# A change to a kernel

A Trainium2 kernel in Tile for eight cores. Each change is traced through the code before it is run; then its result is given, and at the end why.

## The inputs

From the reference program:

~~~python
D_MODEL = 2048
BATCH = 1
SEQ = 256
DEPTH = 1
CTX_LEN = 256
GRID_W = 64
Q_BLOCK = 128
ROPE_THETA = 10000.0
EPS = 1e-6
ADA_CHUNKS = 6
A_HEADS = 16
A_KV_HEADS = 4
A_HEAD_DIM = 128
B_HEADS = 8
B_HEAD_DIM = 64
B_V_DIM = 2 * B_HEAD_DIM
A_Q = A_HEADS * A_HEAD_DIM
A_KV = A_KV_HEADS * A_HEAD_DIM
B_QK = B_HEADS * 2 * B_HEAD_DIM
B_V = B_HEADS * B_V_DIM
KV_WIDTH = 2 * A_KV + B_QK + B_V
IN_WIDTH = KV_WIDTH + A_Q + B_QK + 2 * D_MODEL
D_FF = -(-8 * D_MODEL // (3 * 256)) * 256
kernel_name = "hybrid_gqa_diffattn_prefix_dit_block"
_drawn_inputs = setup_float32
def setup_float32(seed: int = 0) -> dict:
    key = jax.random.key(0)
    ks = jax.random.split(key, 24)
    f32 = jnp.float32
    L = DEPTH
    def w(k, shape, fan_in, s=1.0):
        return jax.random.normal(k, shape, f32) * (s * fan_in ** -0.5)
    def gain(k, shape):
        return 1.0 + 0.05 * jax.random.normal(k, shape, f32)
    return {
        'x': jax.random.normal(ks[0], (BATCH, SEQ, D_MODEL), f32),
        'c': jax.random.normal(ks[1], (BATCH, D_MODEL), f32),
        'ctx': jax.random.normal(ks[2], (BATCH, CTX_LEN, D_MODEL), f32),
        'c_ctx': jax.random.normal(ks[3], (D_MODEL,), f32),
        'w_ada': w(ks[4], (L, D_MODEL, ADA_CHUNKS * D_MODEL), D_MODEL, 0.5),
        'b_ada': 0.02 * jax.random.normal(ks[5], (L, ADA_CHUNKS * D_MODEL), f32),
        'norm1_g': gain(ks[6], (L, D_MODEL)),
        'w_in': w(ks[7], (L, D_MODEL, IN_WIDTH), D_MODEL),
        'q_norm_a': gain(ks[8], (L, A_HEAD_DIM)),
        'k_norm_a': gain(ks[9], (L, A_HEAD_DIM)),
        'q_norm_b': gain(ks[10], (L, B_HEAD_DIM)),
        'k_norm_b': gain(ks[11], (L, B_HEAD_DIM)),
        'lam_q1': 0.1 * jax.random.normal(ks[12], (L, B_HEAD_DIM), f32),
        'lam_k1': 0.1 * jax.random.normal(ks[13], (L, B_HEAD_DIM), f32),
        'lam_q2': 0.1 * jax.random.normal(ks[14], (L, B_HEAD_DIM), f32),
        'lam_k2': 0.1 * jax.random.normal(ks[15], (L, B_HEAD_DIM), f32),
        'subln_g': gain(ks[16], (L, B_V_DIM)),
        'w_br_a': w(ks[17], (L, A_Q, D_MODEL), A_Q),
        'w_br_b': w(ks[18], (L, B_V, D_MODEL), B_V),
        'w_out': w(ks[19], (L, D_MODEL, D_MODEL), D_MODEL),
        'norm2_g': gain(ks[20], (L, D_MODEL)),
        'w_ff_gate': w(ks[21], (L, D_MODEL, D_FF), D_MODEL),
        'w_ff_up': w(ks[22], (L, D_MODEL, D_FF), D_MODEL),
        'w_ff_down': w(ks[23], (L, D_FF, D_MODEL), D_FF),
    }
def setup_float32(seed=0):
    import zlib
    import numpy as np
    out = dict(_drawn_inputs(seed))
    spreads = {}
    factors = {'norm1_g': 8.0,
     'q_norm_a': 8.0,
     'k_norm_a': 8.0,
     'q_norm_b': 8.0,
     'k_norm_b': 8.0,
     'lam_q1': 8.0,
     'lam_k1': 4.166,
     'lam_q2': 64.0,
     'lam_k2': 8.0,
     'subln_g': 7.505,
     'norm2_g': 3.681}
    for name, (base, spread) in spreads.items():
        noise = np.random.default_rng([zlib.crc32(name.encode()), seed]).standard_normal(out[name].shape)
        drawn = base * np.exp(spread * noise) if base else spread * noise
        out[name] = __import__('jax').numpy.asarray(drawn.astype(out[name].dtype))
    for name, factor in factors.items():
        out[name] = (out[name] * factor).astype(out[name].dtype)
    return out
def setup_inputs():
    return {k: jnp.asarray(v).astype(jnp.bfloat16) for k, v in setup_float32(0).items()}
~~~

## The kernel

This version passes the check below. Parts that the changes do not touch are left out, as marked.

~~~python
import math
import numpy as np
import ml_dtypes
import concourse.bass as bass
from concourse import mybir
BF = mybir.dt.bfloat16
F32 = mybir.dt.float32
F16 = mybir.dt.float16
AF = mybir.ActivationFunctionType
ALU = mybir.AluOpType
AX = mybir.AxisListType
C8 = ("core_a", "core_b", "hbm")
EPS = 1e-6
GROUPS = [list(range(8))]
LIMIT = 4
def input_shard_spec():
    return {
        "ctx": (None, C8, None),
        "w_br_a": (None, None, C8),
        "w_br_b": (None, None, C8),
        "w_out": (None, None, C8),
        "w_ff_gate": (None, None, C8),
        "w_ff_up": (None, None, C8),
        "w_ff_down": (None, C8, None),
    }
def _rope_tables():
    def ang(hd):
        nf = hd // 4
        freqs = (10000.0 ** (-np.arange(nf, dtype=np.float32) / nf)).astype(np.float32)
        row = np.repeat(np.arange(4, dtype=np.float32), 64)
        col = np.tile(np.arange(64, dtype=np.float32), 4)
        return np.concatenate([row[:, None] * freqs, col[:, None] * freqs], axis=-1)
    a, b = ang(128), ang(64)
    t = np.concatenate([np.cos(a), np.sin(a), np.cos(b), np.sin(b)], axis=-1).astype(np.float16)
    return np.ascontiguousarray(t.reshape(2, 128, 192).transpose(1, 0, 2))
def kernel(tc, ins, outs):
    nc = tc.nc
    V, A, P, T, S = nc.vector, nc.scalar, nc.gpsimd, nc.tensor, nc.sync
    SYNC = mybir.DependencyInfo(mybir.DependencyClass.Sync, mybir.DependencyReason.DATA)
    NOSYNC = mybir.DependencyInfo(mybir.DependencyClass.NoSync, mybir.DependencyReason.DATA)
    hist = []
    def wd(dst, src):
        d = S.dma_start(out=dst, in_=src)
        if len(hist) >= 8:
            tc.add_manual_dep(d.ins, hist[-LIMIT].ins.name, SYNC, reason="bound the loads in flight")
        hist.append(d)
        return d
# ... lines 48 to 51 left out
    with tc.sbuf_pool(name="cst", bufs=1) as cst, \
# ... lines 53 to 56 left out
        def bank(name="pb"):
            return psp.tile([128, 512], F32, tag="b", name=name)
        def bankp(name="pp"):
            return ppp.tile([128, 512], F32, tag="p", name=name)
        def bankb(name="pbb"):
            return psp.tile([128, 1024], BF, tag="b", name=name)
        def bankbp(name="ppb"):
            return ppp.tile([128, 1024], BF, tag="p", name=name)
        def bankh(name="pbh"):
            return psp.tile([128, 1024], F16, tag="b", name=name)
        def slot():
            return ring.tile([128, 4096], BF, tag="w", name="w")
        g1 = cst.tile([128, 8, 2, 2, 2], F32, name="g1")
        gg = cst.tile([128, 8, 2], F32, name="gg")
        bufA = cst.tile([128, 4144], BF, name="bufA")
        bufO = cst.tile([128, 8, 256], BF, name="bufO")
        bufB = cst.tile([128, 2, 8, 256], BF, name="bufB")
        hbuf = cst.tile([128, 8192], BF, name="hbuf")
        hT = hbuf[:, 0:4096].bitcast(F16).rearrange("p (k n) -> p k n", k=16)
        hcT = hbuf[:, 4096:8192].bitcast(F16).rearrange("p (k n) -> p k n", k=16)
        cg = bufA[:, 0:4096].bitcast(F16).rearrange("p (r k n) -> p r k n", r=8, k=16)
        xg = bufB[:].rearrange("p j r n -> p (j r n)").bitcast(F16).rearrange("p (r k n) -> p r k n", r=8, k=16)
        kvg = bufB[:].rearrange("p j r n -> p (j r n)").bitcast(F16).rearrange("p (r n) -> p r n", r=8)
        with tc.collective(replica_groups=GROUPS, shared_outs=[g1[:], gg[:], bufA[:], bufB[:], bufO[:]], sems=16) as cc:
            sem = list(cc.sems)
            def send(dst, src, pat="R p f -> S p R f", form="repeat", s=None):
                s = sem.pop(0) if s is None else s
                inc = cc.remote_dma_broadcast_einops(dst, src, remote_sem=s, **{form: pat})
                return lambda **k: cc.wait_inc(s, inc, acquire=[dst], **k)
            def bcast(*a, block=False, **k):
                send(*a, **k)(block_collective=block)
            sv = cst.tile([128, 128], BF, name="sv")
            tgb = cst.tile([128, 1024], F32, name="tgb")
# ... lines 90 to 92 left out
            sq2 = cst.tile([128, 2, 256], F32, name="sq2")
            sqb = cst.tile([128, 2, 256], BF, name="sqb")
            onec = cst.tile([128, 1], BF, name="onec")
            xst = sq2[:].rearrange("p j n -> p (j n)").bitcast(F16).rearrange("p (i k n) -> p i k n", i=2, k=16)
            scr = cst.tile([128, 2, 384], F32, name="scr")
            act = scr[:].rearrange("p t n -> p (t n)").bitcast(BF).rearrange("p (k n) -> p k n", k=6)
            TA = cst.tile([128, 2, 2, 2, 128], F32, name="TA")
            wl = TA[:].rearrange("p a b c d -> p (a b c d)").bitcast(BF).rearrange("p (k g c) -> p k g c", k=16, g=2)
            ident = cst.tile([128, 128], BF, name="ident")
            identh = cst.tile([128, 128], F16, name="identh")
            grp = cst.tile([128, 128], F32, name="grp")
            mhalf = cst.tile([128, 16], F32, name="mhalf")
            ones = cst.tile([128, 128], F32, name="ones")
            rope = scr[:].rearrange("p t n -> p (t n)")[:, 0:192].bitcast(F16).rearrange("p (t n) -> p t n", t=2)
            gv = cst.tile([1, 896], BF, name="gv")
            gq = cst.tile([128, 384], F32, name="gq")
            sg = cst.tile([128, 128], F32, name="sg")
            onesb = cst.tile([1, 128], BF, name="onesb")
            svT = cst.tile([128, 62], F32, name="svT")
            n1g = svT[:, 32:48]
            th = cst.tile([128, 32], F32, name="th")
            sc = cst.tile([128, 16, 2], F16, name="sc")
            A1 = cst.tile([128, 8, 2, 2], F32, name="A1")
            m1 = cst.tile([128, 2, 2, 2], F32, name="m1")
            xo = cst.tile([128, 2, 256], BF, name="xo")
            def warm(n, bk=bankp):
                pw_ = bk("warm")
                for _ in range(n):
                    T.matmul(pw_[:], identh[:], xst[:].rearrange("p i k n -> p (i k n)")[:, 0:512], start=True, stop=True)
# ... lines 122 to 125 left out
            def load_ada(ch, step=4):
                w = slot()[:, 0:4096].rearrange("p (k c) -> p k c", k=16)
                for k in range(0, 16, step):
                    wd(w[:, k:k + step, :], wada[:, k:k + step, bass.ds(pid * 256 + 2048 * ch, 256)])
                return w
# ... lines 131 to 136 left out
            def ada_mv(w, ch, out2):
                for j in range(2):
                    pm = bank("pm")
                    for k in range(16):
                        T.matmul(pm[:, 0:2], w[:, k, 128 * j:128 * j + 128], sc[:, k, :], start=(k == 0), stop=(k == 15))
                    e_ = V.tensor_scalar(out=out2[j], in0=pm[:, 0:2], scalar1=svT[:, 50 + 6 * j + ch:51 + 6 * j + ch], scalar2=None, op0=ALU.add)
                    m1_done.append(e_)
            win = ins["w_in"][0].rearrange("(k p) c -> p k c", p=128)
            SEGB = ((0, 128, 1024, "u"), (128, 128, 2048, "u"), (256, 128, 5120, "u"))
            SEGA = ((0, 256, 3072, "q"), (256, 128, 0, "h"))
            GT = (6144, 8192)
            def coff(base, kind):
                if kind == "q":
                    return pid * 256 + base
                if kind == "h":
                    return (pid >> 1) * 128 + (pid & 1) * 512 + base
                return pid * 128 + base
            wB, wA = {}, {}
            def load_wi(segs, dst, width, parts, kk):
                ds = []
                for k0, n in parts:
                    w = slot()[:, 0:n * width].rearrange("p (k c) -> p k c", k=n)
                    for a in range(0, n, kk):
                        m = min(kk, n - a)
                        for o, w_, base, kind in segs:
                            ds.append(wd(w[:, a:a + m, o:o + w_], win[:, k0 + a:k0 + a + m, bass.ds(coff(base, kind), w_)]))
                    for k in range(n):
                        dst[k0 + k] = w[:, k, :]
                return ds
            EN = mybir.EngineType
            with tc.manual_schedule(engines={EN.PE, EN.DVE, EN.Activation, EN.Pool, EN.SP}):
# ... lines 168 to 170 left out
                V.memset(onec[:], 1.0)
                A.dma_start(out=sv[0:16, :], in_=ins["c"][0].rearrange("(k p) -> k p", p=128))
                A.dma_start(out=sv[16:32, :], in_=ins["c_ctx"][:].rearrange("(k p) -> k p", p=128))
                A.dma_start(out=ident[:], in_=ident_d[:])
                A.dma_start(out=xc[:, 1, :], in_=ins["ctx"][0].rearrange("n (q d) -> (n q) d", q=4))
                A.activation(th[:, 0:1], mhalf[:, 0:1], AF.Tanh)
                P.dma_start(out=grp[:], in_=grp_d[:])
                P.dma_start(out=sv[32:48, :], in_=ins["norm1_g"][0].rearrange("(k p) -> k p", p=128))
                for nm, o, w_ in (('q_norm_a', 0, 128), ('k_norm_a', 128, 128), ('q_norm_b', 256, 64), ('k_norm_b', 320, 64), ('subln_g', 768, 128), ('lam_q1', 512, 64), ('lam_k1', 576, 64)):
                    P.dma_start(out=gv[:, o:o + w_], in_=ins[nm][:, :])
                V.tensor_copy(identh[:], ident[:])
                pv = bankb()
                T.transpose(pv[:, 0:32], sv[0:32, :], ident[0:32, 0:32])
                V.tensor_copy(svT[:, 0:32], pv[:, 0:32])
                A.activation(th[:], svT[:, 0:32], AF.Tanh, scale=0.5)
                ssq = cst.tile([128, 2], F32, name="ssq")
                jk = hbuf[:, 0:1024].bitcast(F32)
                jk2 = hbuf[:, 1024:2048].bitcast(F32)
                V.scalar_tensor_tensor(out=jk[:, 0:512], in0=xc[:, 0, :], scalar=1.0, in1=xc[:, 0, :], op0=ALU.mult, op1=ALU.mult, accum_out=ssq[:, 0:1])
                A.activation(jk2[:, 0:512], xc[:, 1, :], AF.Square, accum_out=ssq[:, 1:2])
                V.tensor_scalar(out=th[:], in0=th[:], scalar1=0.5, scalar2=0.5, op0=ALU.mult, op1=ALU.add)
                V.tensor_tensor(out=sc[:].rearrange("p k c -> p c k"), in0=th[:].rearrange("p (c k) -> p c k", c=2),
# ... lines 193 to 195 left out
                rsx = cst.tile([128, 2], F32, name="rsx")
                V.tensor_scalar(out=rsx[:], in0=psq[:, 0:2], scalar1=1.0 / 2048, scalar2=EPS, op0=ALU.mult, op1=ALU.add)
                P.tensor_tensor(out=rsx[:], in0=rsx[:], in1=mhalf[:, 0:2], op=ALU.pow)
                V.tensor_scalar(out=xcn[:, 0, :], in0=xc[:, 0, :], scalar1=rsx[:, 0:1], scalar2=None, op0=ALU.mult)
                A.activation(xcn[:, 1, :], xc[:, 1, :], AF.Copy, scale=rsx[:, 1:2])
                for i in range(2):
                    pt = bankh()
# ... lines 203 to 205 left out
                    if i == 0:
                        s0 = sem.pop(0)
                        inc0 = cc.remote_dma_broadcast_einops(xg.rearrange("p r k n -> p r (k n)"), xst[:, 0, :, :].rearrange("p k n -> p (k n)"),
                                                              remote_sem=s0, repeat="R p f -> S p R f")
                        for nm, o, w_ in (('lam_q2', 640, 64), ('lam_k2', 704, 64), ('k_norm_b', 384, 64)):
                            P.dma_start(out=gv[:, o:o + w_], in_=ins[nm][:, :])
                        pv2 = bankb()
                        T.transpose(pv2[:, 0:62], sv[0:62, :], ident[0:62, 0:62])
                        V.tensor_copy(svT[:, 32:62], pv2[:, 32:62])
                for ch in range(2):
                    ada_mv(wa[ch], ch, [m1[:, ch, j, :] for j in range(2)])
                inc0 += cc.remote_dma_broadcast_einops(g1[:].rearrange("p r a b c -> p r (a b c)"), m1[:].rearrange("p a b c -> p (a b c)"),
                                                       remote_sem=s0, repeat="R p f -> S p R f")
                warm(10)
                vpair = V.partition_id() & 6
                apair = A.partition_id() & 6
                dA = load_wi(SEGA, wA, 384, ((0, 8), ), 4)
                wA1 = slot()[:, 0:3072].rearrange("p (k c) -> p k c", k=8)
                for k in range(8):
                    wA[8 + k] = wA1[:, k, :]
                for a in (0, 4):
                    for o, w_, base, kind in SEGA:
                        wd(wA1[:, a:a + 4, o:o + w_], win[:, 8 + a:12 + a, bass.ds(coff(base, kind), w_)])
                    if a == 0:
                        S.dma_start(out=rope, in_=rope_d[:])
                for d in dA[:4]:
                    tc.add_manual_dep(d.ins, m1_done[-1].ins.name, SYNC, reason="the first exchanges go ahead of the loads")
                cc.wait_inc(s0, inc0, acquire=[g1[:], bufB[:]])
                V.scalar_tensor_tensor(out=A1[:], in0=g1[:, :, 1, :, :], scalar=1.0,
                                       in1=n1g.rearrange("p (r j) -> p r j", r=8).unsqueeze(3).to_broadcast([128, 8, 2, 2]),
                                       op0=ALU.add, op1=ALU.mult)
                def modulate(hdst, src, cond):
                    for k in range(16):
                        r, j = k // 2, k % 2
                        sca, shi = A1[:, r, j, cond:cond + 1], g1[:, r, 0, j, cond:cond + 1]
                        dst, s_ = hdst[:, k, :].rearrange("p (r n) -> p r n", r=8), src[:, :, k, :]
                        if k % 3 != 2:
                            last = V.tensor_scalar(out=dst, in0=s_, scalar1=sca, scalar2=shi, op0=ALU.mult, op1=ALU.add)
                        else:
                            lasta = A.activation(dst, s_, AF.Identity, bias=shi, scale=sca)
                    return last, lasta
                mods = modulate(hT, xg, 0)
                wait_c = send(cg.rearrange("p r k n -> p r (k n)"), xst[:, 1, :, :].rearrange("p k n -> p (k n)"))
                tc.add_manual_dep(cc.last_trigger.ins, dA[2].ins.name, SYNC, reason="the first loads go ahead of the exchange of ctx")
                for d in mods:
                    tc.add_manual_dep(cc.last_trigger.ins, d.ins.name, SYNC, reason="the buffer of x is free when ctx has come")
            load_wi(SEGB, wB, 384, ((0, 8), (8, 8)), 4)
            wgt = [slot()[:, 0:4096].rearrange("p (k c) -> p k c", k=16) for _ in range(2)]
            for ab in (0, 1):
                for k in range(0, 16, 4):
                    wd(wgt[ab][:, k:k + 4, :], win[:, k:k + 4, bass.ds(pid * 256 + GT[ab], 256)])
            own = cst.tile([128, 8], F32, name="own")
            S.dma_start(out=own[:], in_=own_d[:].rearrange("a p r -> p a r")[:, bass.ds(pid, 1), :].rearrange("p a r -> p (a r)"))
            wd(xo[:], ins["x"][0].rearrange("(t p) c -> p t c", p=128)[:, :, bass.ds(pid * 256, 256)])
            def wload(src, nk, step):
                w = slot()[:, 0:256 * nk].rearrange("p (k c) -> p k c", k=nk)
                for k in range(0, nk, step):
                    wd(w[:, k:k + step, :], src[0].rearrange("(k p) c -> p k c", p=128)[:, k:k + step, :])
                return w
            wba = wload(ins["w_br_a"], 16, 4)
            wbb = wload(ins["w_br_b"], 8, 4)
            for ch in (2, 3, 4):
                wa[ch] = load_ada(ch)
            wot = wload(ins["w_out"], 16, 2)
            qk = cst.tile([128, 2, 5, 128], F16, name="qk")
            kc = cst.tile([128, 2, 2, 128], F16, name="kc")
            vv = cst.tile([128, 4, 2, 128], BF, name="vv")
            kT = cst.tile([128, 2, 512], F16, name="kT")
            qT = cst.tile([128, 4, 256], F16, name="qT")
            P.memset(qT[:, 2:4, :], 0.0)
            oT = cst.tile([128, 3, 256], BF, name="oT")
            def f_tile(n, name):
                return tmp.tile([128, 384], F32, tag="f", bufs=7, name=name)[:, 0:n]
            def sums(parts, n, width, mid=None):
                sj = tmp.tile([128, 384], F32, tag="sj", bufs=2, name="sj")[:, 0:n * width]
                A.activation(sj, parts, AF.Square, scale=width ** -0.5)
                ms = tmp.tile([128, 4], F32, tag="ms", bufs=4, name="ms")
                V.reduce_sum(ms[:, 0:n], sj.rearrange("p (n w) -> p n w", n=n), axis=AX.X)
                V.tensor_scalar(out=ms[:, 0:n], in0=ms[:, 0:n], scalar1=EPS, scalar2=None, op0=ALU.add)
                rr = tmp.tile([128, 4], F32, tag="rr", bufs=6, name="rr")
                if mid is not None:
                    mid()
                P.tensor_tensor(out=rr[:, 0:n], in0=ms[:, 0:n], in1=mhalf[:, 0:n], op=ALU.pow)
                return rr
            ad = cst.tile([128, 4, 2, 2], F32, name="ad")
            gm = cst.tile([128, 2], F32, name="gm")
            A2 = cst.tile([128, 2], F32, name="A2")
            xso0 = cst.tile([128, 256], BF, name="xso0")
            xso1 = cst.tile([128, 262], BF, name="xso1")
            xso = [xso0[:].rearrange("p (j c) -> p j c", j=2), xso1[:, 0:258].rearrange("p (j c) -> p j c", j=2)]
            xoT = cst.tile([128, 2, 256], BF, name="xoT")
# ... lines 297 to 318 left out
            def amerge(t):
                pba = bank("pba")
                for j in range(2):
                    for r in range(8):
                        for hd in range(2):
                            T.matmul(pba[:, 128 * j:128 * j + 128], wba[:, 2 * r + hd, 128 * j:128 * j + 128], bA[:, t, r, hd, :],
                                     start=(r == 0 and hd == 0), stop=(r == 7 and hd == 1))
                ma = f_tile(256, "ma")
                V.scalar_tensor_tensor(out=ma.rearrange("p (j n) -> p j n", j=2), in0=tg[:, 0, :, 128 * t:128 * t + 128], scalar=1.0,
                                       in1=pba[:, 0:256].rearrange("p (j n) -> p j n", j=2), op0=ALU.add, op1=ALU.mult)
                mas.append(ma)
            def x_cols():
                pxo = bankb("pxo")
                for j in range(2):
                    for t in range(2):
                        T.transpose(pxo[:, 256 * j + 128 * t:256 * j + 128 * t + 128], xo[:, t, 128 * j:128 * j + 128], ident[:])
                A.copy(xoT[:].rearrange("p a b -> p (a b)"), pxo[:, 0:512])
# ... lines 336 to 348 left out
            G = steps()
            done = [0]
            def step():
                c_ = next(G, 9.0)
                done[0] += 1
                return c_
            def fill(us):
                while us > 0:
                    us -= step()
            def fill_to(n):
                while done[0] < n and step() < 9:
                    pass
            class Attn:
                def __init__(self, insts, vidx, bf, bb):
                    self.bf, self.bb = bf, bb
                    self.insts, self.vidx = insts, vidx
                    self.ps, self.nb, self.pr, self.sm, self.rc, self.st = [], [], [], [], {}, {}
                    self.pt, self.po = {}, {}
                def score(self):
                    for qt, inst in self.insts:
                        ps = self.bf("sc")
                        T.matmul(ps[:], qT[:, inst, 128 * qt:128 * qt + 128], kT[:, inst // 2, :], start=True, stop=True)
                        self.ps.append(ps)
                def soft(self, i):
                    nm = tmp.tile([128, 1], F32, tag="nm", bufs=8, name="nm")
                    V.tensor_reduce(out=nm[:], in_=self.ps[i][:], axis=AX.X, op=ALU.max, negate=True)
                    pr = tmp.tile([128, 512], BF, tag="pr", bufs=4, name="pr")
                    sm = tmp.tile([128, 1], F32, tag="sm", bufs=8, name="sm")
                    A.activation(pr[:], self.ps[i][:], AF.Exp, bias=nm[:], accum_out=sm[:])
                    self.pr.append(pr)
                    self.sm.append(sm)
                def recip(self, i):
                    rc = tmp.tile([128, 1], F32, tag="rc", bufs=8, name="rc")
                    V.reciprocal(rc[:], self.sm[i][:])
                    self.rc[i] = rc
                def trans(self, i):
                    self.pt[i] = self.bb("pT")
                    for m in range(4):
                        T.transpose(self.pt[i][:, m * 128:m * 128 + 128], self.pr[i][:, 128 * m:128 * m + 128], ident[:])
                def copy(self, i, eng):
                    st = tmp.tile([128, 512], BF, tag="st", bufs=4, name="st")
                    (V.tensor_copy if eng is V else A.copy)(st[:], self.pt[i][:, 0:512])
                    self.st[i] = st
                def out(self, i):
                    self.po[i] = self.bf("po")
                    for m in range(4):
                        T.matmul(self.po[i][:, 0:128], self.st[i][:, m * 128:m * 128 + 128], vv[:, m, self.vidx, :], start=(m == 0), stop=(m == 3))
            with tc.manual_schedule(engines={EN.PE, EN.DVE, EN.Activation, EN.Pool}):
                pA = [bank("pa") for _ in range(2)]
                pCA = [bank("pca") for _ in range(2)]
                def proj_A(k0, lat):
                    h_, pb, c0 = (hT, pA, 0) if lat else (hcT, pCA, 256)
                    for k in range(k0, k0 + 4):
                        for rt in range(2):
                            T.matmul(pb[rt][:, 0:384 - c0], h_[:, k, 128 * rt:128 * rt + 128], wA[k][:, c0:384], start=(k == 0), stop=(k == 15))
# ... lines 404 to 407 left out
                for o, w_, s_ in ((0, 128, 128 ** -0.5), (128, 128, 1.0), (256, 64, 64 ** -0.5), (320, 64, 1.0)):
                    V.tensor_scalar(out=gq[:, o:o + w_], in0=pgv[0][:, o:o + w_], scalar1=s_, scalar2=None, op0=ALU.mult)
                A.activation(sg[:], pgv[1][:, 256:384], AF.Copy, scale=0.8)
                T.matmul(pgv[1][:, 384:385], gv[:, 128:256], onesb[:, 0:1], start=True, stop=True)
                T.matmul(pgv[1][:, 385:386], gv[:, 320:448], onesb[:, 0:1], start=True, stop=True)
                TB = cst.tile([128, 2, 2, 2, 64], F32, name="TB")
                wait_c()
                modulate(hcT, cg, 1)
                def tables(tb, half, base, segs, rts=(0, 1)):
                    for rt in rts:
                        cosv, sinv = rope[:, rt, base:base + half], rope[:, rt, base + half:base + 2 * half]
                        for i, o in segs:
                            g_ = gq[:, o:o + 2 * half]
                            V.tensor_tensor(out=tb[:, rt, 0, i, :].rearrange("p (h d) -> p h d", h=2), in0=cosv.unsqueeze(1).to_broadcast([128, 2, half]),
                                            in1=g_.rearrange("p (h d) -> p h d", h=2), op=ALU.mult)
                            V.scalar_tensor_tensor(out=tb[:, rt, 1, i, 0:half], in0=sinv, scalar=-1.0, in1=g_[:, half:2 * half], op0=ALU.mult, op1=ALU.mult)
                            V.tensor_tensor(out=tb[:, rt, 1, i, half:2 * half], in0=sinv, in1=g_[:, 0:half], op=ALU.mult)
                tables(TA, 64, 0, ((0, 0), (1, 128)))
                lv = tmp.tile([128, 384], F32, tag="f", bufs=7, name="lv")[:, 0:256].rearrange("p (a b) -> p a b", a=4)
                V.tensor_copy(lv[:].rearrange("p a b -> p (a b)"), pgv[1][:, 0:256])
                gk = cst.tile([128, 2], F32, name="gk")
                V.tensor_copy(gk[:], pgv[1][:, 384:386])
                lp = tmp.tile([128, 384], F32, tag="f", bufs=7, name="lp")[:, 0:128].rearrange("p (a b) -> p a b", a=2)
                V.tensor_tensor(out=lp[:], in0=lv[:, 0:4:2, :], in1=lv[:, 1:4:2, :], op=ALU.mult)
                ls = cst.tile([128, 2], F32, name="ls")
                V.reduce_sum(ls[:], lp[:], axis=AX.X)
                A.activation(ls[:], ls[:], AF.Exp)
                nlam = cst.tile([128, 1], F32, name="nlam")
                V.tensor_tensor(out=nlam[:], in0=ls[:, 1:2], in1=ls[:, 0:1], op=ALU.subtract)
                V.tensor_scalar(out=nlam[:], in0=nlam[:], scalar1=-0.2, scalar2=None, op0=ALU.add)
                proj_A(4, 1)
                warm(4)
                for k0, lat in ((0, 0), (4, 0), (8, 1), (8, 0), (12, 1), (12, 0)):
                    proj_A(k0, lat)
                kvx = cst.tile([128, 4, 128], F16, name="kvx")
                for rt in range(2):
                    A.copy(kvx[:, 2 + rt, :], pA[rt][:, 256:384])
                for rt in range(2):
                    V.tensor_copy(kvx[:, rt, :], pCA[rt][:, 0:128])
                wait_kv = send(kvg, kvx[:].rearrange("p m d -> p (m d)"))
                msa = cst.tile([128, 8], F32, name="msa")
                rra = cst.tile([128, 8], F32, name="rra")
                def rope_A(x_, rts, tb_, shape):
                    t1a = f_tile(256, "t1a").rearrange("p (u d) -> p u d", u=2)
                    t2a = f_tile(256, "t2a").rearrange("p (u d) -> p u d", u=2)
                    V.tensor_tensor(out=t1a, in0=x_[0], in1=tb_(0, 0, 128), op=ALU.mult)
                    for h in range(2):
                        lo, hi = 64 * h, 64 * h + 64
                        V.tensor_tensor(out=t2a[:, :, lo:hi], in0=x_[1 + h], in1=tb_(1, lo, hi), op=ALU.mult)
                    x3 = f_tile(256, "x3").rearrange("p (u d) -> p u d", u=2)
                    V.tensor_tensor(out=x3, in0=t1a, in1=t2a, op=ALU.add)
                    return x3
                def pow_A(lo, hi):
                    V.tensor_scalar(out=msa[:, lo:hi], in0=msa[:, lo:hi], scalar1=EPS, scalar2=None, op0=ALU.add)
                    P.tensor_tensor(out=rra[:, lo:hi], in0=msa[:, lo:hi], in1=mhalf[:, 0:hi - lo], op=ALU.pow)
                def q_A(rt):
                    a3 = pA[rt][:, 0:256].rearrange("p (u d) -> p u d", u=2)
                    return rope_A((a3, a3[:, :, 64:128], a3[:, :, 0:64]), rt,
                                  lambda c, lo, hi: TA[:, rt, c, 0:1, lo:hi].to_broadcast([128, 2, hi - lo]), None)
                def sq_A(rt):
                    sj = tmp.tile([128, 384], F32, tag="sj", bufs=2, name="sj")
                    for u in range(2):
                        A.activation(sj[:, 0:128], pA[rt][:, 128 * u:128 * u + 128], AF.Square, scale=128 ** -0.5, accum_out=msa[:, 2 * rt + u:2 * rt + u + 1])
                sq_A(0)
                x31 = q_A(1)
# ... lines 473 to 475 left out
                for u in range(2):
                    A.activation(qk[:, 0, u, :], x30[:, u, :], AF.Copy, scale=rra[:, u:u + 1])
                tables(TB, 32, 128, ((0, 320), (1, 256)), (0,))
                V.tensor_tensor(out=qk[:, 1, 0:2, :], in0=x31, in1=rra[:, 2:4].unsqueeze(2).to_broadcast([128, 2, 128]), op=ALU.mult)
                wait_kv()
                fill(5.0)
                pkq = bankh("pkq")
                for rt in range(2):
                    for u in range(2):
                        T.transpose(pkq[:, 256 * u + 128 * rt:256 * u + 128 * rt + 128], qk[:, rt, u, :], identh[:])
                tables(TB, 32, 128, ((0, 320), (1, 256)), (1,))
                kvp = lambda e, w: kvg[:, bass.ds(e, 2), :][:, w, :].rearrange("p (m d) -> p m d", m=4)
                kraw = lambda e, m0, lo, hi: kvp(e, 0)[:, m0:m0 + 2, lo:hi]
                ksq = tmp.tile([128, 512], F32, tag="ksq", bufs=1, name="ksq")
                A.activation(ksq[:].rearrange("p (m d) -> p m d", m=4), kvp(apair, 0), AF.Square, scale=128 ** -0.5)
                A.copy(qT[:, 0:2, :].rearrange("p a b -> p (a b)"), pkq[:, 0:512])
                A.copy(vv[:, :, 0, :], kvp(apair, 1))
                V.reduce_sum(msa[:, 4:8], ksq[:].rearrange("p (m d) -> p m d", m=4), axis=AX.X)
                pow_A(4, 8)
                x3k = rope_A((kraw(vpair, 2, 0, 128), kraw(vpair, 2, 64, 128), kraw(vpair, 2, 0, 64)), None,
                             lambda c, lo, hi: TA[:, :, c, 1, lo:hi], None)
                V.tensor_tensor(out=qk[:, :, 2, :], in0=x3k, in1=rra[:, 6:8].unsqueeze(2).to_broadcast([128, 2, 128]), op=ALU.mult)
                V.tensor_tensor(out=kc[:, :, 0, :], in0=kraw(vpair, 0, 0, 128),
                                in1=rra[:, 4:6].unsqueeze(2).to_broadcast([128, 2, 128]), op=ALU.mult)
                fill(2.5)
                pka = bankh("pka")
                for rt in range(2):
                    T.transpose(pka[:, 256 + rt * 128:384 + rt * 128], qk[:, rt, 2, :], identh[:])
                for rt in range(2):
                    T.transpose(pka[:, rt * 128:rt * 128 + 128], kc[:, rt, 0, :], identh[:])
                V.tensor_scalar(out=kT[:, 0, 0:256], in0=pka[:, 0:256], scalar1=gk[:, 0:1], scalar2=None, op0=ALU.mult)
                A.copy(kT[:, 0, 256:512], pka[:, 256:512])
                fill_to(48)
                BA = Attn([(qt, hd) for qt in range(2) for hd in range(2)], 0, bank, bankb)
                sA, incA = sem.pop(0), []
                def heads(qt, mid=None):
                    poa = bankb("poa")
                    oas = []
                    for hd in range(2):
                        oa = tmp.tile([128, 128], BF, tag="oa", bufs=4, name="oa")
                        if hd == 0:
                            V.tensor_scalar(out=oa[:], in0=BA.po[2 * qt + hd][:, 0:128], scalar1=BA.rc[2 * qt + hd][:], scalar2=None, op0=ALU.mult)
                        else:
                            A.activation(oa[:], BA.po[2 * qt + hd][:, 0:128], AF.Copy, scale=BA.rc[2 * qt + hd][:])
                        oas.append(oa)
                    if mid:
# ... lines 522 to 525 left out
                    V.tensor_copy(oT[:, qt, :], poa[:, 0:256])
                    incA.append(cc.remote_dma_broadcast_einops(bufA[:, 2048 * qt:2048 * qt + 2048].rearrange("p (r b) -> p r b", r=8), oT[:, qt, :],
                                                               remote_sem=sA, repeat="R p f -> S p R f"))
                x4 = []
                sjs = [tmp.tile([128, 384], F32, tag="sj", bufs=2, name="sj")[:, 0:256] for _ in range(2)]
                ms = cst.tile([128, 16], F32, name="msb")
                rr = cst.tile([128, 16], F32, name="rrb")
                def rms_B(lo, hi):
                    V.tensor_scalar(out=ms[:, lo:hi], in0=ms[:, lo:hi], scalar1=EPS, scalar2=None, op0=ALU.add)
                    P.tensor_tensor(out=rr[:, lo:hi], in0=ms[:, lo:hi], in1=mhalf[:, 0:hi - lo], op=ALU.pow)
                def squares_B():
                    for rt in range(2):
                        x4.append(pB[rt][:, 0:384].rearrange("p (u s d) -> p u s d", u=3, s=2)[:, 0:3:2, :, :])
                    for rt in range(2):
                        A.activation(sjs[rt], x4[rt], AF.Square, scale=64 ** -0.5)
                        A.copy(vv[:, 2 + rt, 1, :], pB[rt][:, 128:256])
                def sums_B():
                    for rt in range(2):
                        V.reduce_sum(ms[:].rearrange("p (a b) -> p a b", a=2)[:, :, 2 * rt:2 * rt + 2], sjs[rt].rearrange("p (a s w) -> p a s w", a=2, s=2), axis=AX.X)
                    rms_B(0, 4)
                    rms_B(8, 12)
                xks = []
                def rows_B(rt):
                    t1 = f_tile(256, "t1").rearrange("p (u s d) -> p u s d", u=2, s=2)
                    t2 = f_tile(256, "t2").rearrange("p (u s d) -> p u s d", u=2, s=2)
                    V.tensor_tensor(out=t1, in0=x4[rt], in1=TB[:, rt, 0, :, :].unsqueeze(2).to_broadcast([128, 2, 2, 64]), op=ALU.mult)
                    for h in range(2):
                        lo, hi = 32 * h, 32 * h + 32
                        so, sh = 32 - 32 * h, 64 - 32 * h
                        V.tensor_tensor(out=t2[:, :, :, lo:hi], in0=x4[rt][:, :, :, so:sh], in1=TB[:, rt, 1, :, lo:hi].unsqueeze(2).to_broadcast([128, 2, 2, 32]), op=ALU.mult)
                    xks.append((t1, t2))
                def rows_B2(rt):
                    t1, t2 = xks[rt]
                    xk = f_tile(256, "xk")
                    (V if rt else P).tensor_tensor(out=xk, in0=t1.rearrange("p u s d -> p (u s d)"), in1=t2.rearrange("p u s d -> p (u s d)"), op=ALU.add)
                    xks[rt] = xk
                def scale_B(rt):
                    for u in range(2):
                        for s_ in range(2) if rt == 0 else ():
                            A.activation(qk[:, 0, 3 + u, 64 * s_:64 * s_ + 64], xks[0][:, 128 * u + 64 * s_:128 * u + 64 * s_ + 64], AF.Copy, scale=rr[:, 8 * u + s_:8 * u + s_ + 1])
                        if rt:
                            V.tensor_tensor(out=qk[:, 1, 3 + u, :].rearrange("p (s d) -> p s d", s=2), in0=xks[1][:, 128 * u:128 * u + 128].rearrange("p (s d) -> p s d", s=2),
                                            in1=rr[:, 8 * u + 2:8 * u + 4].unsqueeze(2).to_broadcast([128, 2, 64]), op=ALU.mult)
                sjc = f_tile(256, "sjc")
                def ctx_B():
                    for rt in range(2):
                        A.activation(sjc[:, 128 * rt:128 * rt + 128], pCB[rt][:, 0:128], AF.Square, scale=64 ** -0.5)
                def ctx_B2():
                    V.reduce_sum(ms[:, 4:8], sjc.rearrange("p (a w) -> p a w", a=4), axis=AX.X)
                    rms_B(4, 8)
                def ctx_B3():
                    for rt in range(2):
                        V.tensor_tensor(out=kc[:, rt, 1, :].rearrange("p (s d) -> p s d", s=2), in0=pCB[rt][:, 0:128].rearrange("p (s d) -> p s d", s=2),
                                        in1=rr[:, 4 + 2 * rt:6 + 2 * rt].unsqueeze(2).to_broadcast([128, 2, 64]), op=ALU.mult)
# ... lines 580 to 613 left out
                ctx_B3()
                cc.wait_inc(sA, sum(incA), acquire=[bufA[:, 0:4096]], block_collective=False)
                fill(1.2)
                pkq = bankh("pkq")
# ... lines 618 to 630 left out
                B = Attn([(qt, 2 + s) for qt in range(2) for s in range(2)], 1, bankp, bankbp)
                sB, incB = sem.pop(0), []
                def diff(g):
                    nl = tmp.tile([128, 1], F32, tag="nl", name="nl")
                    V.tensor_tensor(out=nl[:], in0=B.rc[2 * g + 1][:], in1=nlam[:], op=ALU.mult)
                    o0 = tmp.tile([128, 128], F32, tag="o0", name="o0")
                    V.tensor_scalar(out=o0[:], in0=B.po[2 * g][:, 0:128], scalar1=B.rc[2 * g][:], scalar2=None, op0=ALU.mult)
                    o1 = tmp.tile([128, 128], F32, tag="o1", name="o1")
                    V.scalar_tensor_tensor(out=o1[:], in0=B.po[2 * g + 1][:, 0:128], scalar=nl[:], in1=o0[:], op0=ALU.mult, op1=ALU.add)
                    so = tmp.tile([128, 1], F32, tag="so", name="so")
                    oj = tmp.tile([128, 128], F32, tag="oj", name="oj")
                    A.activation(oj[:], o1[:], AF.Square, scale=128 ** -0.5, accum_out=so[:])
                    return o1, so
                def diff_r(o1, so):
                    V.tensor_scalar(out=so[:], in0=so[:], scalar1=EPS, scalar2=None, op0=ALU.add)
                    ro = tmp.tile([128, 1], F32, tag="ro", name="ro")
                    P.tensor_tensor(out=ro[:], in0=so[:], in1=mhalf[:, 0:1], op=ALU.pow)
                    return o1, ro
                def send_B(g, o1, ro, f):
                    ob = tmp.tile([128, 128], BF, tag="ob", name="ob")
                    V.scalar_tensor_tensor(out=ob[:], in0=o1[:], scalar=ro[:], in1=sg[:], op0=ALU.mult, op1=ALU.mult)
                    fill(f)
                    pob = bankb("pob")
                    T.transpose(pob[:, 0:128], ob[:], ident[:])
                    A.copy(oT[:, 2, 128 * g:128 * g + 128], pob[:, 0:128])
                    incB.append(cc.remote_dma_broadcast_einops(bufO[:, :, 128 * g:128 * g + 128], oT[:, 2, 128 * g:128 * g + 128], remote_sem=sB, repeat="R p f -> S p R f"))
# ... lines 657 to 684 left out
                send_B(1, *d1, 0.9)
                cc.wait_inc(sB, sum(incB), acquire=[bufO[:]], block_collective=False)
                fill_to(10000)
                mg = cst.tile([128, 2, 2, 128], BF, name="mg")
                xn_ = cst.tile([128, 2, 2, 128], BF, name="xnew")
# ... lines 690 to 692 left out
                def merge(t):
                    pbb = bankp("pbb")
                    for j in range(2):
                        for r in range(8):
                            T.matmul(pbb[:, 128 * j:128 * j + 128], wbb[:, r, 128 * j:128 * j + 128], bufO[:, r, 128 * t:128 * t + 128], start=(r == 0), stop=(r == 7))
                    mb = f_tile(256, "mb")
                    V.scalar_tensor_tensor(out=mb.rearrange("p (j n) -> p j n", j=2), in0=tg[:, 1, :, 128 * t:128 * t + 128], scalar=1.0,
                                           in1=pbb[:, 0:256].rearrange("p (j n) -> p j n", j=2), op0=ALU.add, op1=ALU.mult)
                    sent4.append(V.tensor_tensor(out=mg[:, t, :, :].rearrange("p j n -> p (j n)"), in0=mas[t], in1=mb, op=ALU.add))
                    bcast(bufB[:, t, :, :], mg[:, t, :, :].rearrange("p j n -> p (j n)"))
# ... lines 703 to 726 left out
            onesh = cst.tile([128, 1], F16, name="onesh")
            P.memset(onesh[:], 1.0)
            gfin = gq[:].bitcast(F16).rearrange("p (a n) -> p a n", a=3)
            onesk = cst.tile([128, 128], BF, name="onesk")
            P.memset(onesk[:], 1.0)
            drs = cst.tile([128, 2, 2, 128], BF, name="drs")
            rB = cst.tile([128, 256], F32, name="rB")
            rBc = []
            scf = cst.tile([128, 16], F32, name="scf")
            P.tensor_copy(scf[:], sc[:, :, 0])
            e5 = bufA[:, 2048:4144].rearrange("p (r c) -> p r c", r=8)
            def row_sums():
# ... lines 739 to 744 left out
                ss2 = cst.tile([128, 2], F32, name="ss2")
                V.reduce_sum(ss2[:], e5[:, :, 258:262].bitcast(F32).rearrange("p r t -> p t r"), axis=AX.X)
                V.tensor_scalar(out=ss2[:], in0=ss2[:], scalar1=EPS, scalar2=None, op0=ALU.add)
                rs2 = cst.tile([128, 2], F32, name="rs2")
                P.tensor_tensor(out=rs2[:], in0=ss2[:], in1=mhalf[:, 0:2], op=ALU.pow)
                return rs2
            def make_rB(rs2):
                prs = bank("prs")
                for t in range(2):
                    V.tensor_scalar(out=drs[:, 0, t, :], in0=ident[:], scalar1=rs2[:, t:t + 1], scalar2=None, op0=ALU.mult)
                    V.scalar_tensor_tensor(out=drs[:, 1, t, :], in0=ident[:], scalar=rs2[:, t:t + 1], in1=drs[:, 0, t, :], op0=ALU.mult, op1=ALU.subtract)
                for i in range(2):
                    T.matmul(prs[:, 0:256], onesk[:], drs[:, i, :, :].rearrange("p t n -> p (t n)"), start=(i == 0), stop=(i == 1))
                rBc.append(V.tensor_copy(rB[:], prs[:, 0:256]))
# ... lines 759 to 762 left out
            for c0, nc_, per in ((0, 320, 6), (320, 384, 4)):
# ... lines 764 to 773 left out
                if c0 == 0:
                    for d in hist[-6:]:
                        tc.add_manual_dep(d.ins, sent4[1].ins.name, SYNC, reason="the exchange of the merged rows goes ahead of the loads")
                    n0 = len(hist)
            for d in hist[n0:n0 + 4]:
                tc.add_manual_dep(d.ins, sent5[1].ins.name, SYNC, reason="the exchange of the rows goes ahead of the loads")
            def ff_w(f, gu, k):
                if f == 5:
                    return wl[:, k, :, :].rearrange("p a b -> p (a b)")
                return wg[0, k][:, gu, 128 * f:128 * f + 128] if f < 2 else wg[320, k][:, gu, 128 * f - 256:128 * f - 128]
            V.memset(act[64:128, 5, :], 0.0)
            def ff_mm(fts, hooks={}):
                pg = {f: [(bank if f in (2, 5) else bankp)("pgu") for _ in range(2 if f < 5 else 1)] for f in fts}
                first = fts[0] == 0
                if len(fts) > 1:
# ... lines 789 to 794 left out
                    for i, (k0, n, w) in enumerate(lasts if first else ()):
                        c_ = (V.tensor_copy if i % 2 else A.copy)(wl[:, k0:k0 + n, :, :], w[:, :, :, 256:320])
                        tc.add_manual_dep(c_.ins, sqs[2 if i % 2 else 1].ins.name, NOSYNC, reason="the exchange of the rows goes ahead of the copies")
# ... lines 798 to 805 left out
            def ff_ev(pg):
                for f, pb in pg.items():
# ... lines 808 to 811 left out
                    bs = tmp.tile([128, 2], F32, tag="bs", bufs=4, name="bs")
# ... lines 813 to 841 left out
            def own_rows(t):
                for r in range(8):
                    A.activation(xm[:, t, r, :, :], xn_[:, t, :, :], AF.Copy, scale=own[:, r:r + 1])
            def gate_mv():
                pm = bank("pm")
                for j in range(2):
                    for a in range(3):
                        T.matmul(pm[:, j:j + 1], gfin[:, a, 128 * j:128 * j + 128], onesh[:], start=(a == 0), stop=(a == 2))
                gl = cst.tile([128, 2], F32, name="gl")
                V.tensor_tensor(out=gl[:], in0=pm[:, 0:2], in1=svT[:, 55:62:6], op=ALU.add)
                bcast(gg[:], gl[:])
# ... lines 853 to 878 left out
            fin = cst.tile([128, 2, 2, 128], BF, name="fin")
# ... lines 880 to 883 left out
                def mm(pd, s0, n, ks):
                    for c in range(s0, s0 + n):
                        for k in ks:
                            T.matmul(pd[:, 128 * (c - s0):128 * (c - s0) + 128], wdn[k // 2][:, k % 2, 1024 * h + 128 * c:1024 * h + 128 * c + 128],
                                     act[:, k, 128 * t:128 * t + 128], start=(c == s0 and k == 0), stop=(c == s0 + n - 1 and k == 4))
# ... lines 889 to 906 left out
            def scatter(t, hs):
                s_, inc = sem.pop(0), 0
                for h in hs:
                    inc += cc.remote_dma_broadcast_einops(bi[:, t, h, :, :], pT[:, t, h, :, :], remote_sem=s_, rearrange="R p S f -> S p R f")
                return lambda: cc.wait_inc(s_, inc, acquire=[bi[:, t, h, :, :] for h in hs], block_collective=False)
            def gather(t, hs, wait):
                wait()
                s_, inc = sem.pop(0), 0
                for h in hs:
                    pf = bank("pf")
                    for r in range(8):
                        T.matmul(pf[:, 0:128], bi[:, t, h, r, :], ident[:], start=(r == 0), stop=(r == 7))
                    (V.tensor_copy if t and h else A.copy)(fin[:, t, h, :], pf[:, 0:128])
                    inc += cc.remote_dma_broadcast_einops(bo[:, t, h, :, :], fin[:, t, h, :], remote_sem=s_, repeat="R p f -> S p R f")
                cc.wait_inc(s_, inc, acquire=[bo[:, t, h, :, :] for h in hs], block_collective=False)
            with tc.manual_schedule(engines={EN.PE}):
                for h in range(2):
# ... lines 924 to 935 left out
~~~

## The check

Each version is built for the chip and then run in the instruction-level simulator with its race detector on. The run must end, and the outputs must be finite and agree with the reference within bounds. A version can fail by a data race, a semaphore race, a deadlock, NaN or inf, wrong values, a read of memory that it has not written, or a refusal by the build. The simulator fills memory that was never written with NaN and refuses most reads of bytes that still belong to an earlier tile. Tile gives a tile its slot at its first write; tiles of one tag take their slots in the order in which the code first writes them, while other ready work may be reordered; a deadlock over slots is found when the kernel is built. The race detector takes semaphore waits and drains, with what follows from them, as order. Queue order serves between TensorE's matmuls and transposes, except in the row-tile case below; on another engine it does not order a compute instruction's write after an earlier compute instruction's read, whatever the distance. It also counts as data races, when nothing orders them, two engines on one PSUM bank and 32-partition quadrant, reads included; two matmuls from different row tiles of one tiling mode into one bank and quadrant; and two Pool instructions in which different Q7 cores both read or both write the same 16 partitions, the cores being counted from each operand's start partition. A wait on an engine's compute instruction covers its earlier compute instructions. Most reads of SBUF or PSUM bytes last written under another tensor's name are refused, padding included.

## Change 1, to the kernel above

~~~diff
--- before.py
+++ after.py
@@ -2,6 +2,7 @@
 import numpy as np
 import ml_dtypes
 import concourse.bass as bass
+from concourse.libnrt import PhysicalAddress, get_dma_mask_from_physical, logical_to_physical_core_id
 from concourse import mybir
 BF = mybir.dt.bfloat16
 F32 = mybir.dt.float32
@@ -217,8 +218,6 @@
                 inc0 += cc.remote_dma_broadcast_einops(g1[:].rearrange("p r a b c -> p r (a b c)"), m1[:].rearrange("p a b c -> p (a b c)"),
                                                        remote_sem=s0, repeat="R p f -> S p R f")
                 warm(10)
-                vpair = V.partition_id() & 6
-                apair = A.partition_id() & 6
                 dA = load_wi(SEGA, wA, 384, ((0, 8), ), 4)
                 wA1 = slot()[:, 0:3072].rearrange("p (k c) -> p k c", k=8)
                 for k in range(8):
@@ -439,12 +438,20 @@
                 warm(4)
                 for k0, lat in ((0, 0), (4, 0), (8, 1), (8, 0), (12, 1), (12, 0)):
                     proj_A(k0, lat)
+                s_kv = sem.pop(0)
+                told = cc.remote_sem_update_broadcast(s_kv, release=[bufA[:, 0:4096]]).ins.remote_sem_inc()
                 kvx = cst.tile([128, 4, 128], F16, name="kvx")
                 for rt in range(2):
                     A.copy(kvx[:, 2 + rt, :], pA[rt][:, 256:384])
                 for rt in range(2):
                     V.tensor_copy(kvx[:, rt, :], pCA[rt][:, 0:128])
-                wait_kv = send(kvg, kvx[:].rearrange("p m d -> p (m d)"))
+                kvf = kvx[:].rearrange("p m d -> p (m d)")
+                for arm in tc.SwitchCoreId([EN.Pool], n=128):
+                    for lg in (arm.logical ^ 1, arm.logical):
+                        to = PhysicalAddress.from_phys(logical_to_physical_core_id(lg, arm.node_id_4, trn_type="TRN2"))
+                        mask = get_dma_mask_from_physical(arm.pa.phys, to.phys)
+                        cc.remote_dma(kvg[:, arm.logical % 2, :], kvf, remote_sem=s_kv, pid=to.pnc, routing_id=to.rid, dma_engine_mask=mask)
+                wait_kv = lambda: cc.wait_inc(s_kv, told + 2 * bin(mask).count("1"), acquire=[kvg[:, 0:2, :]])
                 msa = cst.tile([128, 8], F32, name="msa")
                 rra = cst.tile([128, 8], F32, name="rra")
                 def rope_A(x_, rts, tb_, shape):
@@ -484,18 +491,18 @@
                     for u in range(2):
                         T.transpose(pkq[:, 256 * u + 128 * rt:256 * u + 128 * rt + 128], qk[:, rt, u, :], identh[:])
                 tables(TB, 32, 128, ((0, 320), (1, 256)), (1,))
-                kvp = lambda e, w: kvg[:, bass.ds(e, 2), :][:, w, :].rearrange("p (m d) -> p m d", m=4)
-                kraw = lambda e, m0, lo, hi: kvp(e, 0)[:, m0:m0 + 2, lo:hi]
+                kvp = lambda w: kvg[:, w, :].rearrange("p (m d) -> p m d", m=4)
+                kraw = lambda m0, lo, hi: kvp(0)[:, m0:m0 + 2, lo:hi]
                 ksq = tmp.tile([128, 512], F32, tag="ksq", bufs=1, name="ksq")
-                A.activation(ksq[:].rearrange("p (m d) -> p m d", m=4), kvp(apair, 0), AF.Square, scale=128 ** -0.5)
+                A.activation(ksq[:].rearrange("p (m d) -> p m d", m=4), kvp(0), AF.Square, scale=128 ** -0.5)
                 A.copy(qT[:, 0:2, :].rearrange("p a b -> p (a b)"), pkq[:, 0:512])
-                A.copy(vv[:, :, 0, :], kvp(apair, 1))
+                A.copy(vv[:, :, 0, :], kvp(1))
                 V.reduce_sum(msa[:, 4:8], ksq[:].rearrange("p (m d) -> p m d", m=4), axis=AX.X)
                 pow_A(4, 8)
-                x3k = rope_A((kraw(vpair, 2, 0, 128), kraw(vpair, 2, 64, 128), kraw(vpair, 2, 0, 64)), None,
+                x3k = rope_A((kraw(2, 0, 128), kraw(2, 64, 128), kraw(2, 0, 64)), None,
                              lambda c, lo, hi: TA[:, :, c, 1, lo:hi], None)
                 V.tensor_tensor(out=qk[:, :, 2, :], in0=x3k, in1=rra[:, 6:8].unsqueeze(2).to_broadcast([128, 2, 128]), op=ALU.mult)
-                V.tensor_tensor(out=kc[:, :, 0, :], in0=kraw(vpair, 0, 0, 128),
+                V.tensor_tensor(out=kc[:, :, 0, :], in0=kraw(0, 0, 128),
                                 in1=rra[:, 4:6].unsqueeze(2).to_broadcast([128, 2, 128]), op=ALU.mult)
                 fill(2.5)
                 pka = bankh("pka")
~~~

### Trace

1. Hunks in order.
 - Import: adds three address helpers, with no device effect.
 - Hunk 2: removes the registers `vpair` and `apair` (`partition_id() & 6` on DVE and Activation).
 - Hunk 3: replaces the eight-core `send(kvg, kvx)` with a semaphore broadcast that releases `bufA[:, 0:4096]`. A Pool switch over cores follows, with two `remote_dma` per arm into `kvg[:, arm.logical % 2, :]`, and a wait on `s_kv` for `told + 2 * popcount(mask)`. It touches `bufA`, `bufB` (as `kvg`), `kvx` and one semaphore.
 - Hunk 4: `kvp` and `kraw` lose the pair argument and read slots 0 and 1 of `kvg`. PSUM banks, tags and tile sizes are unchanged.

2. Slot contents. `coff` for kind "h" is `(pid >> 1) * 128 + (pid & 1) * 512`. Core 0 projects columns 0..127 and core 1 columns 512..639, so the even core holds K of a KV head and the odd core V.
 - Before, core r landed in slot r and core 5 read slots 4 and 5 (`5 & 6 = 4`): K from core 4, V from core 5.
 - Now core 4 runs `lg` = 5, 4 and writes slot `4 % 2 = 0` on both. Core 5 runs `lg` = 4, 5 and writes slot 1 on both. Core 5 then reads `kvp(0)` = K from 4 and `kvp(1)` = V from 5.
 - First pair: core 0 writes slot 0 on cores 1 and 0; core 1 writes slot 1 on cores 0 and 1. Last pair: core 6 writes slot 0 and core 7 slot 1 on both.
 - The data match the old form, given that `arm.logical` has the parity of `pid`, which the pairing by `& 6` also assumes for ranks.

3. Shapes. `kvg` is `bufB` viewed as F16: 2*8*256 = 4096 elements, 8 slots of 512. `kvf` is `kvx` flattened, 4*128 = 512 F16. Source and destination are both [128, 512] with a contiguous row of 1024 bytes in SBUF, so the DMA neither casts nor touches PSUM. `kvp(w)` gives [128, 4, 128] and `kraw(2, 64, 128)` gives [128, 2, 64], as before. Blocks 0 and 1 of `kvx` are context and 2 and 3 latent, which agrees with `m0` = 0 for `kc` and 2 for `x3k`.

4. Can a partner's write reach `bufB` while this core still reads it as `xg`? The readers of `xg` are the sixteen modulate operations.
 - `tc.add_manual_dep(cc.last_trigger.ins, d.ins.name, SYNC, ...)` holds this core's ctx send behind the last DVE and the last Activation operation of that modulation, and a wait on an engine's compute instruction covers its earlier compute instructions.
 - The partner's `wait_c()` needs this core's part of ctx. Its `modulate(hcT, cg, 1)` follows, then `proj_A(..., 0)`, then `V.tensor_copy(kvx[:, rt, :], pCA[rt]...)`, and its DMA reads all of `kvx`.
 - The chain is read of `xg`, ctx arrival, `kvx`, DMA. It crosses cores through a semaphore and closes the question for partner and self alike.

5. What did the removed eight-core exchange order besides K and V? `heads` broadcasts `oT` into `bufA[:, 2048 * qt : ...]` on every core, over the bytes of `cg`. A distant core must have finished its `modulate(hcT, cg, 1)` first. Formerly the arrival of its `kvx` showed that. A pairwise exchange alone would say nothing about cores 2..7 to core 0.
 - The change adds `cc.remote_sem_update_broadcast(s_kv, release=[bufA[:, 0:4096]])`, which covers exactly the columns that `heads` writes (0..4095). It stands after the modulation, and `release` names the buffer whose accessors must be done.
 - All readers of `cg` precede it in the code; `proj_A` reads only `hcT`. Each core's `wait_kv()` includes `told`, and the blocking default is kept where the later waits pass `block_collective=False`. So the first `sA` send comes after all eight notices, and the suspicion fails.

6. Semaphore arithmetic. The wait requires the notices plus two DMA arrivals, one from the pair core and one from self. In every arm the targets are `logical ^ 1` and `logical`, so each core receives exactly two transfers and the factor 2 is right.
 - Can different increments meet the wait early? `s_kv` comes from `sem.pop(0)` and has this one wait. If the target is the full sum of everything that will arrive, no subset reaches it, so mixing notices and DMA completions is harmless.
 - `mask` is whatever the last arm left: arm 127's mask to itself. Does the pair transfer have the same number of engines? The DMA page of the Trainium skill says each participating engine posts its own +1, so a popcount per transfer is the matching unit. Equality of the two popcounts depends on `get_dma_mask_from_physical`, whose body is not printed. Nothing shown makes them differ: every call has the same shape, and only the route varies.
 - `told` comes from `remote_sem_inc()` of the broadcast, and the printed lines do not contradict it as the total arriving at each core. This stays a residual risk without a finding.

7. Could Pool deadlock? In Pool order, the notice waits for the DVE and Activation modulations, which need only `wait_c`, A1 and `g1`. The two DMAs wait for `kvx`, which needs PE, DVE and Activation work placed earlier. The next `pow_A` instructions on Pool come after these. No earlier instruction on the other engines waits for a later Pool result, so the switch delays Pool but closes no cycle. Each core sends before it waits, so neither partner waits for the other's wait.

8. Reads after the wait. `wait_kv` acquires `kvg[:, 0:2, :]`, and every read is of slots 0 or 1: `ksq`, `vv[:, :, 0, :]`, `x3k` and `kc[:, :, 0, :]`. Both slots are fully written on every core, 512 of 512 columns, through the `bufB` view. No read of slots 2..7 remains, so the stale x there is never taken for K or V.

9. Later writes to `bufB`. `merge` broadcasts `mg` into all of `bufB[:, t, :, :]`. A core's `kvg` readers feed `kT`, `vv`, then `BA` and `oT`. Its `sA` sends therefore follow those reads, and every core waits on `sA` before `merge`. `heads` is partly left out, but its printed send reads `oT`. `kvx` is never rewritten, so a late DMA read of it is harmless.

10. Names. No printed line still uses `vpair` or `apair`. `mask` is read when `wait_kv()` runs, and no printed line rebinds it in between. `wait_kv()` is called without arguments, as the new lambda allows. The number of semaphores popped stays the same. The switch issues DMAs from Pool, an engine the manual schedule includes.

11. Weighing. The riskiest new access is the first `heads` broadcast into a distant core's `bufA`, no longer covered by an eight-core data exchange. It is closed by the release notice counted in `told`. The overwrite of `xg` is closed by the dependency on the ctx trigger. What remains is whether `told` and the mask's popcount equal the increments that arrive; a mismatch would appear as a hang or a race. The forecast is a pass.

Verdict before the run: it passes the check (chance of passing: 77 in 100).

### Result

The version passed the check.

## Why change 1 passed

A near version failed with a data race:

~~~text
concourse.bass_interp.WorkerRaceCondition: Worker process crashed during simulation: 1 (exit code 1), 2 (exit code 1), 3 (exit code 1), 4 (exit code 1), 5 (exit code 1), 6 (exit code 1), 7 (exit code 1), 8 (exit code 1)
Worker 1 raised bass_rust.RaceCondition: Multi-core race on bufA_111: prior op issued by core 0, current op issued by core 3 (detected on core 0)
WRITE(bufA_111) without proper synchronization with prior op READ(bufA_111) which is core 0 Activation instruction #17, but this WRITE is only synchronized with core 0 Activation instructions through #13.
[cut]
~~~

From that version to this one:

~~~diff
--- before.py
+++ after.py
@@ -439,4 +439,6 @@
                 for k0, lat in ((0, 0), (4, 0), (8, 1), (8, 0), (12, 1), (12, 0)):
                     proj_A(k0, lat)
+                s_kv = sem.pop(0)
+                told = cc.remote_sem_update_broadcast(s_kv, release=[bufA[:, 0:4096]]).ins.remote_sem_inc()
                 kvx = cst.tile([128, 4, 128], F16, name="kvx")
                 for rt in range(2):
@@ -444,5 +446,5 @@
                 for rt in range(2):
                     V.tensor_copy(kvx[:, rt, :], pCA[rt][:, 0:128])
-                s_kv, kvf = sem.pop(0), kvx[:].rearrange("p m d -> p (m d)")
+                kvf = kvx[:].rearrange("p m d -> p (m d)")
                 for arm in tc.SwitchCoreId([EN.Pool], n=128):
                     for lg in (arm.logical ^ 1, arm.logical):
@@ -450,5 +452,5 @@
                         mask = get_dma_mask_from_physical(arm.pa.phys, to.phys)
                         cc.remote_dma(kvg[:, arm.logical % 2, :], kvf, remote_sem=s_kv, pid=to.pnc, routing_id=to.rid, dma_engine_mask=mask)
-                wait_kv = lambda: cc.wait_inc(s_kv, 2 * bin(mask).count("1"), acquire=[kvg[:, 0:2, :]])
+                wait_kv = lambda: cc.wait_inc(s_kv, told + 2 * bin(mask).count("1"), acquire=[kvg[:, 0:2, :]])
                 msa = cst.tile([128, 8], F32, name="msa")
                 rra = cst.tile([128, 8], F32, name="rra")
~~~

The weak point is `bufA`. `heads` has each core broadcast `oT` into `bufA[:, 2048 * qt:2048 * qt + 2048]` on all eight cores, over the bytes that `modulate(hcT, cg, 1)` reads there. In the kernel before the change, `send(kvg, kvx...)` from every core covered this: `kvx` is computed after that core's modulation of ctx. Here a pairwise `remote_dma` tells a core nothing about the ctx modulation of the six cores outside its pair.

The near version waited for `2 * bin(mask).count("1")` alone. Its message has core 3 writing `bufA` against core 0's read, Activation instruction #17, ordered only through #13. Cores 0 and 3 are not partners; the read is likely one of the Activation operations of the ctx modulation, and the write likely `heads`' broadcast.

The two lines that repair it are `cc.remote_sem_update_broadcast(s_kv, release=[bufA[:, 0:4096]])` and `told + ...` in the wait. All eight cores' notices are now part of the count that readers of `kvg[:, 0:2, :]` need. `kT` and `vv` come from those reads, the attention from them, and `oT` from the attention, so a send from `oT` follows every core's notice. The rule is the message's: a remote write needs synchronization with the prior read.

On a chip. No chip run of this version is shown, and a pass in the simulator leaves that open.

The trace in hindsight. The forecast was right. Step 5 decided it: the right cores, buffer and notice.

Step 5, "the blocking default is kept", is false: by default `cc.wait_inc` executes nothing and holds later accesses to the `acquire=` buffers. The order of the `sA` sends comes through the data instead: `kvg`, `kT` and `vv`, attention, `oT`.

Step 5, "`proj_A` reads only `hcT`", is false: it reads `hT` when `lat` is set, otherwise `hcT`, and `wA[k]` in both cases. None of them is `bufA`, so its conclusion stands.

The pass settles in the simulator step 6's guess about `told` and the mask's popcount, and the pair numbering in step 2. Step 9, "every core waits on `sA` before `merge`", holds through the data too: with `block_collective=False`, `cc.wait_inc` itself stops no core; it holds later accesses to `bufA[:, 0:4096]`. `merge` follows it through `mas`, which `amerge` computes from `bA`; that `bA` is a view of `bufA` is not printed, and part of `heads` is left out too.

To carry over. When an all-core exchange becomes a pairwise one, list which buffers on distant cores its arrival used to free for overwriting, and check that a notice from every core is counted in a wait that the overwriting send depends on through its data.
